# A change to a kernel

A Trainium2 kernel in raw Bass. Each change is traced through the code before it is run; then its result is given, and at the end why.

## The inputs

From the reference program:

~~~python
D_MODEL = 1024
BATCH = 1
SEQ = 256
DEPTH = 2
CHUNK = 64
Q_BLOCK = 128
HEAD_DIM = 64
N_HEADS_TOTAL = D_MODEL // HEAD_DIM
N_HEADS_B = N_HEADS_TOTAL // 4
N_HEADS_A = (N_HEADS_TOTAL - N_HEADS_B) // 2
N_HEADS_C = N_HEADS_TOTAL - N_HEADS_A - N_HEADS_B
DIFF_QK_DIM = HEAD_DIM // 2
DIFF_V_DIM = HEAD_DIM
WIDTH_A = N_HEADS_A * HEAD_DIM
WIDTH_B = N_HEADS_B * DIFF_V_DIM
WIDTH_C = N_HEADS_C * HEAD_DIM
B_QK_WIDTH = N_HEADS_B * 2 * DIFF_QK_DIM
D_MIX = WIDTH_A + WIDTH_B + WIDTH_C
IN_COLS = 3 * WIDTH_A + 2 * B_QK_WIDTH + WIDTH_B + 3 * WIDTH_C
LEFT_CHUNKS = 8
BAND = (LEFT_CHUNKS + 1) * CHUNK
REL_CLIP = 128
D_FF = 2816
NORM_EPS = 1e-6
NEG_INF = -1e30
FFN_RESIDUAL_WEIGHT = 0.5
MEM_LEN = 256
NSA_HEADS = 8
NSA_GROUPS = 2
NSA_HEAD_DIM = 64
CMP_BLOCK = 32
CMP_STRIDE = 16
CMP_HIDDEN = 4 * NSA_HEAD_DIM
SEL_BLOCK = 64
N_SEL = 16
WINDOW = 512
NSA_QBLOCK = 64
FORCE_SCORE = 1e4
GLA_HEADS = 4
GLA_HEAD_DK = 64
GLA_HEAD_DV = 128
GLA_RANK = 16
GLA_TAU = 16.0
def setup_inputs(seed=0):
    out = dict(first_inputs(seed))
    for name, value in second_inputs(seed + 1).items():
        if name != "x":
            out[name + "_2"] = value
    return out
def setup_inputs(seed=0):
    import zlib
    import numpy as np
    out = dict(_drawn_inputs(seed))
    spreads = {}
    factors = {'diff_lambda_q1': 3.687,
     'diff_lambda_k1': 8.0,
     'mem_2': 2.956,
     'ln_mix_2': 8.0,
     'b_merge_2': 8.0,
     'nsa_q_norm_2': 8.0,
     'nsa_k_norm_2': 8.0,
     'cmp_pe_2': 30.772,
     'gla_b_gate_2': 8.0,
     'gla_norm_2': 8.0,
     'mem_norm_2': 8.0,
     'mem_w_kv_2': 2.824,
     'mem_q_norm_2': 8.0,
     'mem_k_norm_2': 8.0,
     'ln_mlp_2': 5.934}
    for name, (base, spread) in spreads.items():
        noise = np.random.default_rng([zlib.crc32(name.encode()), seed]).standard_normal(out[name].shape)
        drawn = base * np.exp(spread * noise) if base else spread * noise
        out[name] = jnp.asarray(drawn.astype(out[name].dtype))
    for name, factor in factors.items():
        out[name] = (out[name] * factor).astype(out[name].dtype)
    return out
~~~

## The kernel

This version passes the check below. Parts that the changes do not touch are left out, as marked.

~~~python
import math
from collections import Counter
from contextlib import ExitStack
from dataclasses import dataclass
from typing import Any
import numpy as np
import concourse.bass as bass
from concourse import mybir
F32 = mybir.dt.float32
F32R = mybir.dt.float32r
I32 = mybir.dt.int32
ALU = mybir.AluOpType
ACT = mybir.ActivationFunctionType
AX = mybir.AxisListType
P = 128
S = 256
MT = S // P
D = 1024
KD = D // P
L = 2
EPS = 1e-6
BIG = 1e30
HUGE = 3e38
PIECE = 1024
RING = 4
AHEAD = 3
D_FF = 2816
FFN_STRIPS = D_FF // 256
# ... lines 29 to 34 left out
MLP_STRIPS = 4096 // 512
N_CMP = 15
PIECES2 = 2 * 4 + 13 * 4 + 8 + 12 + KD + MLP_STRIPS * 8
PIECES = L * (PIECES1 + PIECES2)
LEVELS = (128, 64, 32, 16, 8, 4, 2, 1)
SCORE, TURNED, OUT = (4, 5), 6, 7
SEG = ((0, P), (P, S))
BLOCKS = (0, P, 2 * P)
HEAD_COL = {"stick": QKV_C, "band": QKV_A}
# ... lines 44 to 48 left out
    def between(n=1):
        for _ in range(n):
            if work:
                order.append(work.pop(0))
    diff = [("qk", "diff")] + [("unit", "diff", t) for t in range(10)] + [("diff_norm", i) for i in range(3)]
    stick = [("qk", "stick")] + [("unit", "stick", t) for t in range(8)]
    band = [("qk", "band")] + [("unit", "band", t) for t in range(8)]
# ... lines 56 to 64 left out
    ready = lambda: sum(s in order for s in (("diff_norm", 2),)) + sum(
        ("unit", k, t) in order for k in ("stick", "band") for t in (3, 5, 7))
# ... lines 67 to 77 left out
    def between(n=1):
        for _ in range(n):
            if work:
                order.append(work.pop(0))
# ... lines 82 to 157 left out
def f32(a):
    return a.bitcast(F32)
def flat(a):
    return a.rearrange("p a b -> p (a b)")
# ... lines 162 to 190 left out
        hi=sb("hi", [P, RING, PIECE], F32R),
        lo=sb("lo", [P, RING, PIECE], F32R),
        x=sb("x", [P, MT, D]),
        h_hi=sb("h_hi", [P, KD, S], F32R),
        h_lo=sb("h_lo", [P, KD, S], F32R),
# ... lines 196 to 198 left out
        memkv=sb("memkv", [P, MT, 1024]),
# ... lines 200 to 206 left out
        psum=stack.enter_context(nc.psum_tensor("psum", [P, 8, 512], F32)),
# ... lines 208 to 216 left out
        self.ident = consts[:, 0:128]
# ... lines 218 to 229 left out
        self.work_post = tiles(big[:, 4096:6144])
        self.x_cells = (cell(2), cell(2), cell(2))
        self.scale = self.x_cells[2]
        self.f_cells = (cell(2), cell(2), cell(2), cell(2))
        self.eps = cell(1)
        self.inv_freq = cell(8)
        self.pre1 = special[:, 1024:1048].rearrange("p (i k) -> p i k", i=3)
        self.pre2 = special[:, 5536:5560].rearrange("p (i k) -> p i k", i=3)
# ... lines 238 to 244 left out
        self.post = [big[:, 6144 + 1024 * i:7168 + 1024 * i] for i in range(3)]
        self.band = big[:, 9216:10752].rearrange("p (h k) -> p h k", h=NA)
        self.alibi = special[:, 0:1024].rearrange("p (h k) -> p h k", h=NB)
        self.lam_in = special[:, 1056:1184].rearrange("p (i k) -> p i k", i=4)
        self.lam_c = special[:, 1184:1186]
        self.subln = special[:, 1216:1280]
        self.lam_t = special[:, 1280:1312]
# ... lines 252 to 254 left out
        self.lams = cell(8)
# ... lines 256 to 280 left out
        self.merged = self.merge[:, :, 2 * D:3 * D]
# ... lines 282 to 326 left out
        slot = c % RING
        if c >= RING:
            sp.wait_ge(sem["lo"], c - RING + 1)
        sp.dma_start(M.raw[:, slot, :], M.T["stream"][c]).then_inc(landed[slot], 16)
def pool_program(M, sem):
    pool = M.nc.gpsimd
    for c in range(PIECES):
        slot = c % RING
        pool.wait_ge(sem["hi"], c + 1)
        pool.tensor_tensor(M.lo[:, slot, :], M.raw[:, slot, :], f32(M.hi[:, slot, :]),
                           ALU.subtract).then_inc(sem["lo"], 1)
def pe_program(M, V, sem):
    pe, psum, hi, lo = M.nc.tensor, M.psum, M.hi, M.lo
    h_hi, h_lo, y_hi, y_lo, soft, qT, kT = M.h_hi, M.h_lo, M.y_hi, M.y_lo, M.soft, M.qT, M.kT
    n = Counter()
    free = {0: None, 1: None, "turned": None, "out": None}
    def nxt(name, k=1):
        n[name] += k
        return n[name]
    def wait_free(bank):
        if free[bank]:
            pe.wait_ge(sem[free[bank][0]], free[bank][1])
    def product(out, lhs_hi, lhs_lo, rhs_hi, rhs_lo, start, stop):
        pe.matmul(out, lhs_hi, rhs_hi, start=start, stop=False)
        pe.matmul(out, lhs_hi, rhs_lo, start=False, stop=False)
        return pe.matmul(out, lhs_lo, rhs_hi, start=False, stop=stop)
    def strip_piece(c, j, a_hi, a_lo, bank, feats=None):
# ... lines 354 to 360 stand in the diff
                w = slice(i * 512, i * 512 + 512)
                t = product(psum[:, bank + m, :], a_hi[:, k, m * P:m * P + P], a_lo[:, k, m * P:m * P + P],
                            hi[:, slot, w], lo[:, slot, w], k == 0, k == KD - 1)
        t.then_inc(sem["used"], 1)
    def rows_tile(c, m, kt, a_hi, a_lo, bank, start, stop):
        slot = c % RING
        for i in range(2):
            w = slice(i * 512, i * 512 + 512)
            t = product(psum[:, bank + 2 * m + i, :], a_hi[:, kt, m * P:m * P + P], a_lo[:, kt, m * P:m * P + P],
                        hi[:, slot, w], lo[:, slot, w], start, stop)
        return t
    def rows(c, kt, a_hi, a_lo, bank, start, stop=False):
        pe.wait_ge(sem["lo"], c + 1)
        for m in range(MT):
            t = rows_tile(c, m, kt, a_hi, a_lo, bank, start, stop)
        t.then_inc(sem["used"], 1)
    def last_rows(c, kt, n_kt, a_hi, a_lo, bank):
        for m in range(MT):
            for i in range(n_kt):
                if m == 0:
                    pe.wait_ge(sem["lo"], c + i + 1)
                t = rows_tile(c + i, m, kt + i, a_hi, a_lo, bank, False, i == n_kt - 1)
                if m:
# ... lines 384 to 413 stand in the diff
                for m in range(MT):
# ... lines 415 to 421 stand in the diff
            project(c, s)
            pe.wait_ge(sem["ylo"], s)
            for i in range(kts):
                rows(c + 4 + i, i, y_hi, y_lo, 4, s == n0 + 1 and i == 0)
            turn(s)
            c += 4 + kts
        pe.wait_ge(sem["ylo"], n0 + strips)
        last_rows(c, 0, kts, y_hi, y_lo, 4)
        return c + kts
    def turn_qk(kind):
        for col_n, (src, col, _, _) in enumerate(V.qk_jobs(kind, M)):
# ... lines 433 to 452 left out
    def causal_score(slot, q, k, ready):
        pe.wait_ge(sem["qk"], ready)
        wait_free(slot)
        bank = SCORE[slot]
# ... lines 457 to 463 stand in the diff
            keys = (m + 1) * P
# ... lines 465 to 510 left out
        for step in mix1_order():
            what = step[0]
            if what == "strip":
# ... lines 514 to 520 stand in the diff
                turn_qk(step[1])
                turned_qk[step[1]] = n["qk"]
            elif what == "unit":
                kind, t = step[1:]
                units = 8 if kind == "diff" else 6
                if t < units:
# ... lines 527 to 530 left out
                    else:
                        half = slice(64 * (t % 2), 64 * (t % 2) + 64)
# ... lines 533 to 556 left out
            elif what == "rows":
# ... lines 558 to 562 left out
                rows(c0 + 24 + i, kt, y_hi, y_lo, 0, i == 0)
            elif what == "last_rows":
# ... lines 565 to 571 stand in the diff
            strip_c[i] = at
            at += 8 if name == "cmp" else 4
        branch_c = {2: at, 1: at + 4, 0: at + 8}
# ... lines 575 to 737 left out
        for step in mix2_order():
            what = step[0]
            if what == "strip":
# ... lines 741 to 743 left out
                    evicted(i)
# ... lines 745 to 756 stand in the diff
                    evicted(9)
                    pe.wait_ge(sem["wlo"], 2 * layer + 2)
                cc = strip_c[9] + 4 * kv + j
                pe.wait_ge(sem["lo"], cc + 1)
# ... lines 761 to 766 left out
                t.then_inc(sem["used"], 1)
# ... lines 768 to 815 left out
            elif what == "rows":
# ... lines 817 to 820 left out
                if b == 1 and i == 0:
                    pe.wait_ge(sem["branch"], 4 * layer + 2)
                if b == 0 and i == 0:
                    pe.wait_ge(sem["branch"], 4 * layer + 4)
                pe.wait_ge(sem["y2lo"], 10 * layer + Y2_EVENT[4 * b + i])
                rows(branch_c[b] + i, 4 * b + i, y_hi, y_lo, 0, i == 0, i == 3)
# ... lines 827 to 853 stand in the diff
    y_hi, soft = M.y_hi, M.soft
    n = Counter()
    pturn = {0: None, 1: None}
    def nxt(name, k=1):
        n[name] += k
        return n[name]
    def own(instruction):
        instruction.then_inc(sem["act"], 1)
        act.wait_ge(sem["act"], nxt("act"))
    def load(target, source, name="par", **how):
        act.dma_start(target, source, **how).then_inc(sem[name], 16)
# ... lines 865 to 872 stand in the diff
            act.wait_ge(sem["used"], c - RING + 1)
        act.activation(M.hi[:, slot, :], M.raw[:, slot, :], ACT.Copy).then_inc(sem["hi"], 1)
    def rsqrt(cells):
# ... lines 876 to 878 left out
        act.activation(y, t, ACT.Exp, scale=-0.5).then_inc(sem["guess"], 1)
        return nxt("rstd")
    def row_scale(src, scratch, cells):
        for m in range(MT):
# ... lines 883 to 921 stand in the diff
        act_s = V.work_act[:, :, 0:width]
        def project(c, s):
            for j in range(4):
                round_piece(c + j + AHEAD)
            act.wait_ge(sem["used"], c + 4)
            if s == n0:
                act.wait_ge(sem["rstd"], rstd)
            if s:
                act.wait_ge(sem["prod"], s)
            for m in range(MT):
                t = act.activation(act_s[:, m, :], psum[:, m, 0:width], ACT.Silu if gated else ACT.Relu,
                                   scale=V.scale[:, m:m + 1])
            t.then_inc(sem["silu"], 1)
        def turn(c, s):
            act.wait_ge(sem["turned"], s + 1)
            act.wait_ge(sem["used"], c)
            act.activation(flat(y_hi[:, 0:kts, :]), flat(psum[:, 2:2 + kts // 2, :]), ACT.Copy).then_inc(sem["yhi"], 1)
        project(c, n0)
        c += 4
        turn(c, n0)
        for s in range(n0 + 1, n0 + strips):
            project(c, s)
            for i in range(kts):
                round_piece(c + 4 + i + AHEAD)
            c += 4 + kts
# ... lines 947 to 954 stand in the diff
            act.activation(target, psum[:, SCORE[i % 2], 0:S], ACT.Copy, scale=scale).then_inc(sem["qk"], 1)
    def exponentials(slot, segments):
        prob = soft[:, slot, 0, :]
        mn, total = V.stat[slot][0:2]
        for i, (col, width) in enumerate(segments):
            w = slice(col, col + width)
            act.wait_ge(sem["mn"], nxt("mn"))
            t = act.activation(prob[:, w], prob[:, w], ACT.Exp, scale=-1.0, bias=mn[:, i:i + 1],
                               accum_out=total[:, i:i + 1])
        t.then_inc(sem["exp"], 1)
    def high_part(out, src, done, name, scale=1.0):
        act.wait_ge(sem[done[0]], done[1])
        act.activation(out, src, ACT.Copy, scale=scale).then_inc(sem[name], 1)
    def take(dst, bank, y, done):
        for m in range(MT):
# ... lines 970 to 977 stand in the diff
# ... lines 978 to 983 left out
        for step in mix1_order():
# ... lines 985 to 990 stand in the diff
                act.wait_ge(sem["rstd"], rstd)
                take(V.z1[:, :, i * 512:i * 512 + 512], 2, V.scale, f"z{i}")
            elif what == "qk":
                turn_qk(step[1])
            elif what == "unit":
# ... lines 996 to 1014 left out
                if kind == "stick" and 0 <= t - 1 < units:
                    w = soft[:, (t - 1) % 2, 1, 0:384]
                    act.wait_ge(sem["logw"], nxt("logw"))
                    act.activation(w, w, ACT.Exp).then_inc(sem["w"], 1)
            elif what == "diff_norm" and step[1] == 0:
                rsqrt(V.ob_cells)
            elif what == "diff_norm" and step[1] == 2:
                high_part(flat(y_hi[:, 3:5, :]), psum[:, TURNED, :], ("obt", layer + 1), "y1hi")
# ... lines 1023 to 1030 stand in the diff
        for i, name in enumerate(names):
            strip_c[i] = at
            at += 8 if name == "cmp" else 4
        branch_c = {2: at, 1: at + 4, 0: at + 8}
        m_rstd = 0
        def squares(src, scratch, ss):
            for m in range(MT):
                for h in range(4):
                    t = act.activation(scratch[:, m, P * h:P * h + P], src[:, m, P * h:P * h + P], ACT.Square,
                                       accum_out=ss[:, 4 * m + h:4 * m + h + 1])
            t.then_inc(sem["ss"], 1)
# ... lines 1042 to 1070 left out
                t.then_inc(sem["ss"], 1)
# ... lines 1072 to 1076 left out
        for step in mix2_order():
# ... lines 1078 to 1088 left out
                    act.wait_ge(sem["used"], strip_c[i] + 4)
                    act.wait_ge(sem["rstd"], max(rstd, m_rstd))
                    take(V.dests[name], 2 * (i % 2), V.m_cells[2] if name == "mk" else V.scale, "z_" + name)
                elif name == "gr":
                    act.wait_ge(sem["used"], strip_c[i] + 4)
# ... lines 1094 to 1165 left out
            elif what == "branch":
# ... lines 1167 to 1180 stand in the diff
        load(M.special[:, 0:1024], T["special1"])
        load(V.lam_in, T["lams"][layer].partition_broadcast(P))
# ... lines 1183 to 1206 left out
    for c in range(AHEAD):
        round_piece(c)
    act.wait_ge(sem["angles"], 1)
# ... lines 1210 to 1246 stand in the diff
    dve, psum, x = M.nc.vector, M.psum, M.x
# ... lines 1248 to 1251 left out
    def nxt(name, k=1):
        n[name] += k
        return n[name]
# ... lines 1255 to 1257 left out
    def own(instruction):
        instruction.then_inc(sem["dve"], 1)
        dve.wait_ge(sem["dve"], nxt("dve"))
# ... lines 1261 to 1266 left out
        dve.tensor_tensor(y, y, t, ALU.mult).then_inc(sem["rstd"], 1)
        return nxt("rstd")
    def root(cells, width):
        ss = cells[0]
# ... lines 1271 to 1305 stand in the diff
        act_s, prod_s = V.work_act[:, :, 0:width], V.work_prod[:, :, 0:width]
        for s in range(n0, n0 + strips):
            dve.wait_ge(sem["silu"], s + 1)
            if s:
                dve.wait_ge(sem["turned"], s)
            if s == n0:
                dve.wait_ge(sem["rstd"], rstd)
            if gated:
                for m in range(MT):
                    t = dve.scalar_tensor_tensor(prod_s[:, m, :], psum[:, m, width:2 * width], V.scale[:, m:m + 1],
                                                 act_s[:, m, :], ALU.mult, ALU.mult)
            else:
                t = dve.tensor_tensor(prod_s, act_s, act_s, ALU.mult)
            t.then_inc(sem["prod"], 1)
            dve.wait_ge(sem["yhi"], s + 1)
            dve.tensor_tensor(flat(y_lo[:, 0:kts, :]), flat(psum[:, 2:2 + kts // 2, :]), f32(flat(y_hi[:, 0:kts, :])),
                              ALU.subtract).then_inc(sem["ylo"], 1)
            if once and s == n0:
                once()
# ... lines 1325 to 1336 stand in the diff
    def minima(slot, tables, segments):
# ... lines 1338 to 1359 left out
    def take(dst, bank, y, done):
        for m in range(MT):
# ... lines 1362 to 1376 stand in the diff
        def score(kind, u):
# ... lines 1378 to 1443 left out
                dve.wait_ge(sem["rstd"], n["ob"])
# ... lines 1445 to 1449 left out
        for step in mix1_order():
            what = step[0]
            if what == "take" and step[1] % 2 == 0:
                i = step[1]
# ... lines 1454 to 1459 stand in the diff
                if t < units:
# ... lines 1461 to 1467 left out
                if kind == "stick" and 0 <= t - 1 < units:
# ... lines 1469 to 1478 stand in the diff
        dve.tensor_tensor(tmps[1], x2, sin, ALU.mult)
# ... lines 1480 to 1483 left out
    def mix2(layer, c0, rstd):
        names = STRIPS2
        strip_c, at = {}, c0
# ... lines 1487 to 1489 left out
        branch_c = {2: at, 1: at + 4, 0: at + 8}
        m_rstd = 0
        merges = 0
        done = {}
# ... lines 1494 to 1527 left out
                dve.wait_ge(sem["rstd"], done["prep"])
# ... lines 1529 to 1547 left out
                dve.wait_ge(sem["ss"], nxt("ss"))
                done["mq"] = root(V.cells8, P)
            elif i == 1:
                dve.wait_ge(sem["ss"], nxt("ss"))
# ... lines 1552 to 1554 left out
                dve.wait_ge(sem["rstd"], done["mk"])
# ... lines 1556 to 1566 left out
                dve.wait_ge(sem["rstd"], done["mq"])
# ... lines 1568 to 1598 left out
                dve.wait_ge(sem["ss"], nxt("ss"))
                done["gla"] = root(V.cells8, P)
            elif i == 3:
                dve.wait_ge(sem["rstd"], done["gla"])
# ... lines 1603 to 1679 left out
                dve.wait_ge(sem["rstd"], r)
# ... lines 1681 to 1729 left out
        def nsa_unit(t):
# ... lines 1731 to 1748 left out
            elif t < NSA_UNITS:
# ... lines 1750 to 1763 stand in the diff
                features(V.pre2[:, 2, :], y_hi, y_lo, (4, 5, 6, 7))
                dve.wait_ge(sem["ss"], nxt("ss"))
                m_rstd = root(V.m_cells, D)
            elif what == "take":
                i = step[1]
                name = names[i]
                if name in ("nk", "mv", "z3", "gv"):
                    dve.wait_ge(sem["used"], strip_c[i] + 4)
                    dve.wait_ge(sem["rstd"], max(rstd, m_rstd))
                    take(V.dests[name], 2 * (i % 2), V.m_cells[2] if name == "mv" else V.scale, "z_" + name)
                elif name == "merge":
                    cols = slice(512 * merges, 512 * merges + 512)
                    merges += 1
                    dve.wait_ge(sem["used"], strip_c[i] + 4)
# ... lines 1778 to 1787 left out
                dve.wait_ge(sem["used"], strip_c[9] + 8)
# ... lines 1789 to 1809 left out
                nsa_unit(step[1])
# ... lines 1811 to 1828 stand in the diff
    own(dve.tensor_copy(V.pos_f, V.pos_i))
# ... lines 1830 to 1838 left out
    rest = 2 * math.pi - 6.28125
# ... lines 1840 to 1843 left out
    for _ in range(2):
        own(dve.tensor_scalar(turns, angf, math.pi, -2 * math.pi, ALU.is_gt, ALU.mult))
        own(dve.tensor_tensor(angf, angf, turns, ALU.add))
        own(dve.tensor_scalar(turns, angf, -math.pi, 2 * math.pi, ALU.is_lt, ALU.mult))
# ... lines 1848 to 1873 stand in the diff
        M = memory(nc, T, stack)
        V = Views(M)
        sem = {name: stack.enter_context(nc.semaphore("s_" + name)) for name in SEMAPHORES}
        landed = [stack.enter_context(nc.semaphore(f"s_landed{i}")) for i in range(RING)]
# ... lines 1878 to 1895 left out
    both = np.concatenate([gate.reshape(D, FFN_STRIPS, 256), up.reshape(D, FFN_STRIPS, 256)], 2).reshape(D, -1)
# ... lines 1897 to 1913 left out
        before = np.concatenate([ks, kw, kc, vc, q, mq, gr, vs, vw, g, gl, pad, gq, gk, gv], 1)
# ... lines 1915 to 1946 left out
    for i, half in enumerate(LEVELS[1:]):
# ... lines 1948 to 1962 left out
    band = a["rel_bias"][:, :, rel]
# ... lines 1964 to 1967 left out
        "pre1": for_next(np.stack([by_tile(a[n]) for n in ("ffn1_pre_g", "mix_pre_g", "ffn2_pre_g")], 2)),
# ... lines 1969 to 1972 left out
        "pre2": for_next(np.stack([by_tile(a[n]) for n in ("ln_mix_2", "ln_mlp_2", "mem_norm_2")], 2)),
# ... lines 1974 to 1992 left out
~~~

## The check

Each version is built for the chip and then run in the instruction-level simulator with its race detector on. The run must end, and the outputs must be finite and agree with the reference within bounds. A version can fail by a data race, a semaphore race, a deadlock, NaN or inf, wrong values, a read of memory that it has not written, or a refusal by the build. The simulator fills memory that was never written with NaN and refuses most reads of bytes that still belong to an earlier tile.

## Change 1, to the kernel above

~~~diff
--- before.py
+++ after.py
@@ -354,7 +354,7 @@
         pe.wait_ge(sem["lo"], c + 1)
         slot = c % RING
         if feats is not None:
-            pe.wait_ge(sem["xlo"], 4 * feats + j + 1)
+            pe.wait_ge(sem["xlo"], 8 * feats + 4 + j + 1)
         for i in range(2):
             k = 2 * j + i
             for m in range(MT):
@@ -384,30 +384,52 @@
                     t.then_inc(sem["used"], 1)
             if m == 0:
                 t.then_inc(sem["f"], 1)
-    def features(src, banks, ready, until):
+    def turned_tile(src, m, pairs, banks, ready, until):
+        f = n["feats"]
+        for pair in pairs:
+            if ready and pair % 2 == 0:
+                pe.wait_ge(sem[ready], until + 2 * m + pair // 2 + 1)
+            if m:
+                pe.wait_ge(sem["xlo"], 8 * f + pair + 1)
+            for i in range(2):
+                k = 2 * pair + i
+                t = pe.transpose(psum[:, banks[pair], i * P:i * P + P], src[:, m, k * P:k * P + P], V.ident)
+            t.then_inc(sem["xt"], 1)
+    def features(src, banks):
         for m in range(MT):
-            if ready:
-                pe.wait_ge(sem[ready], until + m)
-            for pair, bank in enumerate(banks):
-                for i in range(2):
-                    k = 2 * pair + i
-                    t = pe.transpose(psum[:, bank, i * S + m * P:i * S + m * P + P], src[:, m, k * P:k * P + P],
-                                     V.ident)
+            turned_tile(src, m, range(4), banks, None, 0)
+        n["feats"] += 1
+    def enter(src, banks, ready, until, c, tile_piece, pair_of):
+        f = n["feats"]
+        turned_tile(src, 0, range(4), banks, ready, until)
+        for m in range(MT):
+            for j in range(4):
+                pe.wait_ge(sem["lo"], c + j + 1)
+                pe.wait_ge(sem["xlo"], 8 * f + 4 * m + pair_of(j) + 1)
+                t = tile_piece(c + j, m, j)
                 if m:
-                    t.then_inc(sem["xt"], 1)
+                    t.then_inc(sem["used"], 1)
+                elif j in (1, 2):
+                    turned_tile(src, 1, range(2 * j - 2, 2 * j), banks, ready, until)
         n["feats"] += 1
-        return n["feats"] - 1
-    def x_features(banks):
+    def strip_tile(c, m, j):
+        slot = c % RING
+        for i in range(2):
+            k, w = 2 * j + i, slice(i * 512, i * 512 + 512)
+            t = product(psum[:, m, :], h_hi[:, k, m * P:m * P + P], h_lo[:, k, m * P:m * P + P],
+                        hi[:, slot, w], lo[:, slot, w], k == 0, k == KD - 1)
+        return t
+    def enter_stage(c, banks):
         stage = n["stage"]
         n["stage"] += 1
-        return features(M.x, banks, "x" if stage else None, 2 * stage - 1)
-    def feed_forward(c, strips, gated, n0, feats):
+        enter(M.x, banks, "x" if stage else None, 4 * (stage - 1), c, strip_tile, lambda j: j)
+    def feed_forward(c, strips, gated, n0):
         kts = 2 if gated else 4
-        def project(c, s, feats=None):
+        def project(c, s):
             if s:
                 pe.wait_ge(sem["prod"], s)
             for j in range(4):
-                strip_piece(c + j, j, h_hi, h_lo, 0, feats)
+                strip_piece(c + j, j, h_hi, h_lo, 0)
         def turn(s):
             pe.wait_ge(sem["prod"], s + 1)
             for i in range(kts):
@@ -415,7 +437,6 @@
                     t = pe.transpose(psum[:, 2 + i // 2, (i % 2) * S + m * P:(i % 2) * S + m * P + P],
                                      V.work_prod[:, m, i * P:i * P + P], V.ident)
             t.then_inc(sem["turned"], 1)
-        project(c, n0, feats)
         turn(n0)
         c += 4
         for s in range(n0 + 1, n0 + strips):
@@ -457,7 +478,7 @@
         pe.matmul(psum[:, bank, 0:P], q[:, 0:P], k[:, 0:P], start=True, stop=True)
         pe.matmul(psum[:, bank, P:P + S], q[:, P:S], k, start=True, stop=True).then_inc(sem["score"], 1)
         free[slot] = ("mn", nxt("mn", 2))
-    def mix1(layer, c0, feats):
+    def mix1(layer, c0):
         turned_qk = {}
         def diff_score(u):
             h, m, slot = u // 2, u % 2, u % 2
@@ -514,7 +535,8 @@
                 i, j = step[1:]
                 if i > 1 and j == 0:
                     pe.wait_ge(sem[f"z{i - 2}"], layer + 1)
-                strip_piece(c0 + 4 * i + j, j, h_hi, h_lo, 2 * (i % 2), None if i else feats)
+                if i:
+                    strip_piece(c0 + 4 * i + j, j, h_hi, h_lo, 2 * (i % 2))
             elif what == "qk":
                 for i in {"diff": (0,), "stick": (1, 2, 3), "band": (3, 4, 5)}[step[1]]:
                     pe.wait_ge(sem[f"z{i}"], layer + 1)
@@ -565,7 +587,7 @@
                 pe.wait_ge(sem["y1lo"], 7 * layer + Y1_EVENT[OUT_ORDER[-1]])
                 last_rows(c0 + 24 + KD - 2, OUT_ORDER[-2], 2, y_hi, y_lo, 0)
         return c0 + 24 + KD
-    def mix2(layer, c0, feats):
+    def mix2(layer, c0):
         names = STRIPS2
         strip_c, at = {}, c0
         for i, name in enumerate(names):
@@ -745,12 +767,11 @@
                 a_hi, a_lo = (y_hi, y_lo) if name in ("mk", "mv") else (h_hi, h_lo)
                 if name == "mk" and j == 0:
                     pe.wait_ge(sem["par"], 16 * (8 * L + 9 * (layer + 1)))
-                given = {"nk": feats, "mk": n["feats"] - 1}.get(name)
-                strip_piece(strip_c[i] + j, j, a_hi, a_lo, 2 * (i % 2), given)
+                if i:
+                    strip_piece(strip_c[i] + j, j, a_hi, a_lo, 2 * (i % 2), n["feats"] - 1 if name == "mk" else None)
             elif what == "memory_in":
                 pe.wait_ge(sem["mem_in"], 16 * layer + 16)
-                pe.wait_ge(sem["xlo"], 4 * feats + 4)
-                features(M.memkv, (4, 5, 6, 7), None, 0)
+                features(M.memkv, (4, 5, 6, 7))
             elif what == "cmp":
                 kv, j = step[1:]
                 if kv == 0 and j == 0:
@@ -827,27 +848,28 @@
             elif what == "last_branch":
                 pe.wait_ge(sem["y2lo"], 10 * layer + Y2_EVENT[3])
                 last_rows(branch_c[0] + 2, 2, 2, y_hi, y_lo, 0)
-                feats = features(V.merged, (4, 5, 6, 7), "merged", 2 * layer + 1)
                 c = branch_c[0] + 4
-                for i in range(KD - 2):
-                    if i % 2 == 0:
-                        pe.wait_ge(sem["xlo"], 4 * feats + i // 2 + 1)
-                    if i == 0:
-                        pe.wait_ge(sem["merged"], 2 * layer + 2)
-                    rows(c + i, i, h_hi, h_lo, 0, i == 0)
-                pe.wait_ge(sem["xlo"], 4 * feats + 4)
+                enter(V.merged, (4, 5, 6, 7), "merged", 4 * layer, c,
+                      lambda cc, m, j: rows_tile(cc, m, j, h_hi, h_lo, 0, j == 0, False), lambda j: j // 2)
+                for i in range(4, KD - 2):
+                    rows(c + i, i, h_hi, h_lo, 0, False)
                 last_rows(c + KD - 2, KD - 2, 2, h_hi, h_lo, 0)
                 c += KD
         return c
     pe.wait_ge(sem["const"], 32)
     c = 0
     for layer in range(L):
-        c = feed_forward(c, FFN_STRIPS, True, 2 * layer * FFN_STRIPS, x_features((2, 3, 4, 5)))
-        c = mix1(layer, c, x_features((2, 3, 4, 5)))
-        c = feed_forward(c, FFN_STRIPS, True, (2 * layer + 1) * FFN_STRIPS, x_features((4, 5, 6, 7)))
+        enter_stage(c, (2, 3, 4, 5))
+        c = feed_forward(c, FFN_STRIPS, True, 2 * layer * FFN_STRIPS)
+        enter_stage(c, (2, 3, 4, 5))
+        c = mix1(layer, c)
+        enter_stage(c, (4, 5, 6, 7))
+        c = feed_forward(c, FFN_STRIPS, True, (2 * layer + 1) * FFN_STRIPS)
     for layer in range(L):
-        c = mix2(layer, c, x_features((2, 3, 4, 5)))
-        c = feed_forward(c, MLP_STRIPS, False, 4 * FFN_STRIPS + layer * MLP_STRIPS, x_features((4, 5, 6, 7)))
+        enter_stage(c, (2, 3, 4, 5))
+        c = mix2(layer, c)
+        enter_stage(c, (4, 5, 6, 7))
+        c = feed_forward(c, MLP_STRIPS, False, 4 * FFN_STRIPS + layer * MLP_STRIPS)
     assert c == PIECES
 def act_program(M, V, sem, landed):
     act, psum, T = M.nc.scalar, M.psum, M.T
@@ -865,8 +887,9 @@
     def exp_and_ln():
         act.preload_act_table_set("natural_log_exp_and_others")
     def round_piece(c):
-        if c >= PIECES:
+        if c >= PIECES or c < n["rounded"]:
             return
+        n["rounded"] = c + 1
         slot = c % RING
         act.wait_ge(landed[slot], 16 * (c // RING + 1))
         if c >= RING:
@@ -883,39 +906,51 @@
             t = act.activation(scratch[:, m, :], src[:, m, :], ACT.Square, accum_out=cells[0][:, m:m + 1])
         t.then_inc(sem["ss"], 1)
         return rsqrt(cells)
-    def features(gain, out_hi, banks):
+    def features(gain, out_hi, banks, between=None):
         f = n["feats"]
         n["feats"] += 1
-        for pair, bank in enumerate(banks):
-            act.wait_ge(sem["xt"], 4 * f + pair + 1)
-            for i in range(2):
-                k = 2 * pair + i
-                t = act.activation(out_hi[:, k, :], psum[:, bank, i * S:i * S + S], ACT.Copy,
-                                   scale=1.0 if gain is None else gain[:, k:k + 1])
-            t.then_inc(sem["xhi"], 1)
+        for m in range(MT):
+            toks = slice(m * P, m * P + P)
+            for pair, bank in enumerate(banks):
+                act.wait_ge(sem["xt"], 8 * f + 4 * m + pair + 1)
+                for i in range(2):
+                    k = 2 * pair + i
+                    t = act.activation(out_hi[:, k, toks], psum[:, bank, i * P:i * P + P], ACT.Copy,
+                                       scale=1.0 if gain is None else gain[:, k:k + 1])
+                t.then_inc(sem["xhi"], 1)
+            if m == 0 and between:
+                between()
         return f
-    def x_features(gain, banks):
-        f = features(gain, M.h_hi, banks)
-        act.wait_ge(sem["x"], 2 * n["stage"])
+    def x_features(gain, banks, between=None):
+        f = features(gain, M.h_hi, banks, between)
+        act.wait_ge(sem["x"], 4 * n["stage"])
         n["stage"] += 1
         return f, row_scale(M.x, V.work_sq, V.x_cells)
-    def add_norm(bank, m, done):
-        ss, _, t, y = (a[:, m:m + 1] for a in V.f_cells)
+    def row_squares(bank, m, done):
         act.wait_ge(sem[done[0]], done[1])
         act.activation(V.work_sq[:, m, :], flat(psum[:, bank + 2 * m:bank + 2 * m + 2, :]), ACT.Square,
-                       accum_out=ss).then_inc(sem["fss"], 1)
-        act.wait_ge(sem["fss"], nxt("fss"))
+                       accum_out=V.f_cells[0][:, m:m + 1]).then_inc(sem["fss"], 1)
+        nxt("fss")
+    def row_guess(m):
+        ss, _, t, y = (a[:, m:m + 1] for a in V.f_cells)
+        act.wait_ge(sem["fss"], n["fss"])
         own(act.activation(t, ss, ACT.Ln, scale=1.0 / D, bias=V.eps))
         act.activation(y, t, ACT.Exp, scale=-0.5).then_inc(sem["fguess"], 1)
     def last_rows(c, n_kt, bank, norm):
         round_piece(c + AHEAD)
         f = nxt("f")
         if norm:
-            add_norm(bank, 0, ("f", f))
+            row_squares(bank, 0, ("f", f))
+            row_guess(0)
         for i in range(1, n_kt):
             round_piece(c + i + AHEAD)
         if norm:
-            add_norm(bank, 1, ("used", c + n_kt))
+            row_squares(bank, 1, ("used", c + n_kt))
+        def between():
+            if norm:
+                row_guess(1)
+            round_piece(c + n_kt + AHEAD)
+        return between
     def feed_forward(c, strips, gated, n0, rstd):
         kts = 2 if gated else 4
         width = kts * P
@@ -947,8 +982,7 @@
             turn(c, s)
         if gated:
             exp_and_ln()
-        last_rows(c, kts, 4, gated)
-        return c + kts
+        return c + kts, last_rows(c, kts, 4, gated)
     def turn_qk(kind):
         for i, (_, _, target, scale) in enumerate(V.qk_jobs(kind, M)):
             act.wait_ge(sem["qkt"], nxt("qkt"))
@@ -970,8 +1004,6 @@
             t = act.activation(dst[:, m, :], psum[:, bank + m, 0:dst.shape[2]], ACT.Copy, scale=y[:, m:m + 1])
         t.then_inc(sem[done], 1)
     def mix1(layer, c0, rstd):
-        act.wait_ge(sem["lamp"], layer + 1)
-        act.activation(V.lams[:, 2:4], V.lams[:, 0:2], ACT.Exp).then_inc(sem["lame"], 1)
         def stick_logs(u):
             slot = u % 2
             a = soft[:, slot, 0, 0:384]
@@ -985,6 +1017,9 @@
             what = step[0]
             if what == "strip":
                 round_piece(c0 + 4 * step[1] + step[2] + AHEAD)
+            elif what == "take" and step[1] == 0:
+                act.wait_ge(sem["lamp"], layer + 1)
+                act.activation(V.lams[:, 2:4], V.lams[:, 0:2], ACT.Exp).then_inc(sem["lame"], 1)
             elif what == "take" and step[1] % 2:
                 i = step[1]
                 act.wait_ge(sem["used"], c0 + 4 * i + 4)
@@ -1023,8 +1058,8 @@
             elif what == "rows":
                 round_piece(c0 + 24 + step[1] + AHEAD)
             elif what == "last_rows":
-                last_rows(c0 + 24 + KD - 2, 2, 0, True)
-        return c0 + 24 + KD
+                rest = last_rows(c0 + 24 + KD - 2, 2, 0, True)
+        return c0 + 24 + KD, rest
     def mix2(layer, c0, rstd):
         names = STRIPS2
         strip_c, at = {}, c0
@@ -1167,14 +1202,14 @@
                 if step[1:] == (2, 0):
                     exp_and_ln()
             elif what == "last_branch":
-                last_rows(branch_c[0] + 2, 2, 0, False)
+                rest = last_rows(branch_c[0] + 2, 2, 0, False)
                 c = branch_c[0] + 4
-                features(None, M.h_hi, (4, 5, 6, 7))
+                features(None, M.h_hi, (4, 5, 6, 7), rest)
                 for i in range(KD - 2):
                     round_piece(c + i + AHEAD)
-                last_rows(c + KD - 2, 2, 0, False)
+                rest = last_rows(c + KD - 2, 2, 0, False)
                 c += KD
-        return c
+        return c, rest
     def layer1_loads(layer):
         for i in range(3):
             load(V.post[i], T["post1"][layer, i].partition_broadcast(P))
@@ -1210,37 +1245,37 @@
     act.activation(V.trig_flat, V.hid[0][:, 0:48], ACT.Sin).then_inc(sem["act"], 1)
     n["act"] += 1
     act.wait_ge(sem["const"], 32)
-    c = 0
+    c, rest = 0, None
     for layer in range(L):
         exp_and_ln()
         act.wait_ge(sem["pre1"], 16 * layer + 16)
-        _, rstd = x_features(V.pre1[:, 0, :], (2, 3, 4, 5))
+        _, rstd = x_features(V.pre1[:, 0, :], (2, 3, 4, 5), rest)
         layer1_loads(layer)
-        c = feed_forward(c, FFN_STRIPS, True, 2 * layer * FFN_STRIPS, rstd)
-        _, rstd = x_features(V.pre1[:, 1, :], (2, 3, 4, 5))
-        c = mix1(layer, c, rstd)
-        f, rstd = x_features(V.pre1[:, 2, :], (4, 5, 6, 7))
-        act.wait_ge(sem["xlo"], 4 * f + 4)
+        c, rest = feed_forward(c, FFN_STRIPS, True, 2 * layer * FFN_STRIPS, rstd)
+        _, rstd = x_features(V.pre1[:, 1, :], (2, 3, 4, 5), rest)
+        c, rest = mix1(layer, c, rstd)
+        f, rstd = x_features(V.pre1[:, 2, :], (4, 5, 6, 7), rest)
+        act.wait_ge(sem["xlo"], 8 * f + 8)
         if layer + 1 < L:
             load(V.pre1, T["pre1"][layer + 1], "pre1")
-        c = feed_forward(c, FFN_STRIPS, True, (2 * layer + 1) * FFN_STRIPS, rstd)
+        c, rest = feed_forward(c, FFN_STRIPS, True, (2 * layer + 1) * FFN_STRIPS, rstd)
     for layer in range(L):
         exp_and_ln()
         act.wait_ge(sem["pre2"], 16 * layer + 16)
-        f, rstd = x_features(V.pre2[:, 0, :], (2, 3, 4, 5))
+        f, rstd = x_features(V.pre2[:, 0, :], (2, 3, 4, 5), rest)
         if layer == 0:
             load(V.masks_flat, T["masks"], "masks")
             load_mem()
         layer2_loads(layer)
-        c = mix2(layer, c, rstd)
-        f, rstd = x_features(V.pre2[:, 1, :], (4, 5, 6, 7))
-        act.wait_ge(sem["xlo"], 4 * f + 4)
+        c, rest = mix2(layer, c, rstd)
+        f, rstd = x_features(V.pre2[:, 1, :], (4, 5, 6, 7), rest)
+        act.wait_ge(sem["xlo"], 8 * f + 8)
         if layer + 1 < L:
             load(V.pre2, T["pre2"][layer + 1], "pre2")
             load_mem()
-        c = feed_forward(c, MLP_STRIPS, False, 4 * FFN_STRIPS + layer * MLP_STRIPS, rstd)
+        c, rest = feed_forward(c, MLP_STRIPS, False, 4 * FFN_STRIPS + layer * MLP_STRIPS, rstd)
     assert c == PIECES
-    act.wait_ge(sem["x"], 2 * (L * 5))
+    act.wait_ge(sem["x"], 4 * (L * 5))
     act.dma_start(T["out"].rearrange("b (m p) d -> p (b m) d", p=P), M.x[:, :, :]).then_inc(sem["stored"], 16)
     act.wait_ge(sem["stored"], 16)
 def dve_program(M, V, sem):
@@ -1271,35 +1306,57 @@
         dve.tensor_scalar(ss, ss, 1.0 / width, EPS, ALU.mult, ALU.add).then_inc(sem["var"], 1)
         nxt("var")
         return rsqrt(cells)
-    def features(gain, out_hi, out_lo, banks):
-        for pair, bank in enumerate(banks):
-            dve.wait_ge(sem["xhi"], nxt("xhi"))
-            for i in range(2):
-                k = 2 * pair + i
-                t = dve.scalar_tensor_tensor(out_lo[:, k, :], psum[:, bank, i * S:i * S + S],
-                                             1.0 if gain is None else gain[:, k:k + 1], f32(out_hi[:, k, :]),
-                                             ALU.mult, ALU.subtract)
-            t.then_inc(sem["xlo"], 1)
-    def x_features(gain, banks):
-        features(gain, M.h_hi, M.h_lo, banks)
+    def features(gain, out_hi, out_lo, banks, between=None):
+        for m in range(MT):
+            toks = slice(m * P, m * P + P)
+            for pair, bank in enumerate(banks):
+                dve.wait_ge(sem["xhi"], nxt("xhi"))
+                if gain is None:
+                    both = slice(2 * pair, 2 * pair + 2)
+                    t = dve.tensor_tensor(out_lo[:, both, toks],
+                                          psum[:, bank, 0:S].rearrange("p (i t) -> p i t", i=2),
+                                          f32(out_hi[:, both, toks]), ALU.subtract)
+                else:
+                    for i in range(2):
+                        k = 2 * pair + i
+                        t = dve.scalar_tensor_tensor(out_lo[:, k, toks], psum[:, bank, i * P:i * P + P],
+                                                     gain[:, k:k + 1], f32(out_hi[:, k, toks]), ALU.mult,
+                                                     ALU.subtract)
+                t.then_inc(sem["xlo"], 1)
+            if m == 0 and between:
+                between()
+    def x_features(gain, banks, between=None):
+        features(gain, M.h_hi, M.h_lo, banks, between)
         dve.wait_ge(sem["ss"], nxt("ss"))
         return root(V.x_cells, D)
-    def add_norm(gain, bank, m):
-        f = flat(psum[:, bank + 2 * m:bank + 2 * m + 2, :])
-        ss, v, t, y = (a[:, m:m + 1] for a in V.f_cells)
+    def row_gain(gain, bank, m, scaled, done):
+        ss, v = (a[:, m:m + 1] for a in V.f_cells[0:2])
+        dve.wait_ge(sem[done[0]], done[1])
+        if m:
+            dve.wait_ge(sem["fss"], n["fss"] + 1)
+        own(dve.tensor_tensor(flat(psum[:, scaled:scaled + 2, :]), flat(psum[:, bank + 2 * m:bank + 2 * m + 2, :]),
+                              gain, ALU.mult))
         dve.wait_ge(sem["fss"], nxt("fss"))
-        dve.tensor_scalar(v, ss, 1.0 / D, EPS, ALU.mult, ALU.add)
-        dve.tensor_tensor(V.work_post[:, m, :], f, gain, ALU.mult).then_inc(sem["dve"], 1)
-        dve.wait_ge(sem["dve"], nxt("dve"))
+        own(dve.tensor_scalar(v, ss, 1.0 / D, EPS, ALU.mult, ALU.add))
+    def row_add(m, scaled):
+        v, t, y = (a[:, m:m + 1] for a in V.f_cells[1:4])
         dve.wait_ge(sem["fguess"], nxt("fguess"))
-        own(dve.scalar_tensor_tensor(t, v, y, y, ALU.mult, ALU.mult))
-        own(dve.scalar_tensor_tensor(y, t, 3.0, y, ALU.subtract, ALU.mult))
-        dve.scalar_tensor_tensor(x[:, m, :], V.work_post[:, m, :], y, x[:, m, :], ALU.mult,
-                                 ALU.add).then_inc(sem["x"], 1)
+        own(dve.tensor_scalar(t, y, v, y, ALU.mult, ALU.mult))
+        own(dve.tensor_scalar(y, t, 3.0, y, ALU.subtract, ALU.mult))
+        for half in range(2):
+            w = slice(512 * half, 512 * half + 512)
+            dve.scalar_tensor_tensor(x[:, m, w], psum[:, scaled + half, :], y, x[:, m, w], ALU.mult,
+                                     ALU.add).then_inc(sem["x"], 1)
+    def add_norm(gain, bank, scaled, f, last):
+        row_gain(gain, bank, 0, scaled, ("f", f))
+        row_add(0, scaled)
+        row_gain(gain, bank, 1, bank + 2, ("used", last))
+        return lambda: row_add(1, bank + 2)
     def add_plain(bank, m, done):
         dve.wait_ge(sem[done[0]], done[1])
-        dve.tensor_tensor(x[:, m, :], x[:, m, :], flat(psum[:, bank + 2 * m:bank + 2 * m + 2, :]),
-                          ALU.add).then_inc(sem["x"], 1)
+        for half in range(2):
+            w = slice(512 * half, 512 * half + 512)
+            dve.tensor_tensor(x[:, m, w], x[:, m, w], psum[:, bank + 2 * m + half, :], ALU.add).then_inc(sem["x"], 1)
     def feed_forward(c, strips, gated, n0, rstd, gain, once=None):
         kts = 2 if gated else 4
         width = kts * P
@@ -1325,12 +1382,9 @@
         c += 4 * strips + kts * strips
         f = nxt("f")
         if gated:
-            add_norm(gain, 4, 0)
-            add_norm(gain, 4, 1)
-        else:
-            add_plain(4, 0, ("f", f))
-            add_plain(4, 1, ("used", c))
-        return c
+            return c, add_norm(gain, 4, 0, f, c)
+        add_plain(4, 0, ("f", f))
+        return c, lambda: add_plain(4, 1, ("used", c))
     def low_part(out, src, high, name_hi, name_lo):
         dve.wait_ge(sem[name_hi], nxt(name_hi))
         dve.tensor_tensor(out, src, f32(high), ALU.subtract).then_inc(sem[name_lo], 1)
@@ -1362,15 +1416,6 @@
             t = dve.tensor_scalar(dst[:, m, :], psum[:, bank + m, 0:dst.shape[2]], y[:, m:m + 1], None, ALU.mult)
         t.then_inc(sem[done], 1)
     def mix1(layer, c0, rstd):
-        own(dve.tensor_scalar(V.band, V.band, -1.0, None, ALU.mult))
-        dve.memset(V.band[0:64, :, 192:256], BIG)
-        for i in range(2):
-            own(dve.tensor_tensor_reduce(V.lam_t, V.lam_in[:, 2 * i, :], V.lam_in[:, 2 * i + 1, :], 1.0, 0.0,
-                                         ALU.mult, ALU.add, V.lams[:, i:i + 1]))
-        dve.tensor_scalar(V.subln, V.subln, V.lam_c[:, 1:2], None, ALU.mult).then_inc(sem["lamp"], 1)
-        dve.wait_ge(sem["lame"], layer + 1)
-        own(dve.tensor_tensor(V.lams[:, 4:5], V.lams[:, 3:4], V.lams[:, 2:3], ALU.subtract))
-        own(dve.tensor_tensor(V.lams[:, 5:6], V.lams[:, 4:5], V.lam_c[:, 0:1], ALU.subtract))
         minus_lam = V.lams[:, 5:6]
         o3 = V.ob.rearrange("p (g d) -> p g d", d=64)
         q3 = V.ob2.rearrange("p (g d) -> p g d", d=64)
@@ -1454,6 +1499,10 @@
                 dve.wait_ge(sem["used"], c0 + 4 * i + 4)
                 dve.wait_ge(sem["rstd"], rstd)
                 take(V.z1[:, :, i * 512:i * 512 + 512], 0, V.scale, f"z{i}")
+                if i == 0:
+                    dve.wait_ge(sem["lame"], layer + 1)
+                    own(dve.tensor_tensor(V.lams[:, 4:5], V.lams[:, 3:4], V.lams[:, 2:3], ALU.subtract))
+                    own(dve.tensor_tensor(V.lams[:, 5:6], V.lams[:, 4:5], V.lam_c[:, 0:1], ALU.subtract))
             elif what == "unit":
                 kind, t = step[1:]
                 units = 8 if kind == "diff" else 6
@@ -1469,10 +1518,8 @@
                     late(t - 1)
             elif what == "diff_norm":
                 diff_norm(step[1])
-        nxt("f")
-        add_norm(V.post[1], 0, 0)
-        add_norm(V.post[1], 0, 1)
-        return c0 + 24 + KD
+        c = c0 + 24 + KD
+        return c, add_norm(V.post[1], 0, 6, nxt("f"), c)
     def rotate(q4, cos, sin, tmps):
         x1, x2 = q4[..., 0:8], q4[..., 8:16]
         dve.tensor_tensor(tmps[0], x1, cos, ALU.mult)
@@ -1750,14 +1797,20 @@
                 j, b, g = (t - 1) // 4, (t - 1) // 2 % 2, (t - 1) % 2
                 at = (1 + b) * 8 + 2 * j + g
                 normalise(t % 2, SEG, [V.gates[:, m, at:at + 1] for m in range(MT)])
-        def branch(b, m, gated, name):
+        def branch(b, m):
             g = V.merge[:, m, b * D:b * D + D]
             dve.wait_ge(sem["sigmoid"], 6 * layer + 2 * (2 - b) + m + 1)
             t = dve.tensor_tensor(g, g, flat(psum[:, 2 * m:2 * m + 2, :]), ALU.mult)
-            if b != 2:
-                own(t)
-                t = dve.tensor_tensor(V.merged[:, m, :], V.merged[:, m, :], g, ALU.add)
-            t.then_inc(sem[name], 1)
+            if b == 2:
+                t.then_inc(sem["branch"], 1)
+                return
+            own(t)
+            if b == 1:
+                dve.tensor_tensor(V.merged[:, m, :], V.merged[:, m, :], g, ALU.add).then_inc(sem["branch"], 1)
+                return
+            for half in range(2):
+                w = slice(512 * half, 512 * half + 512)
+                dve.tensor_tensor(V.merged[:, m, w], V.merged[:, m, w], g[:, w], ALU.add).then_inc(sem["merged"], 1)
         for step in mix2_order():
             what = step[0]
             if what == "memory_in":
@@ -1811,18 +1864,17 @@
             elif what == "branch":
                 b, m = step[1:]
                 dve.wait_ge(sem["used"], branch_c[b] + 4)
-                branch(b, m, None, "branch")
+                branch(b, m)
             elif what == "last_branch":
                 c = branch_c[0] + 4
                 dve.wait_ge(sem["f"], nxt("f"))
-                branch(0, 0, None, "merged")
-                dve.wait_ge(sem["used"], c)
-                branch(0, 1, None, "merged")
-                features(None, M.h_hi, M.h_lo, (4, 5, 6, 7))
-                c += KD
+                branch(0, 0)
+                def second_tile():
+                    dve.wait_ge(sem["used"], c)
+                    branch(0, 1)
+                features(None, M.h_hi, M.h_lo, (4, 5, 6, 7), second_tile)
                 add_plain(0, 0, ("f", nxt("f")))
-                add_plain(0, 1, ("used", c))
-        return c
+        return c + KD, lambda: add_plain(0, 1, ("used", c + KD))
     dve.memset(M.small[:, 500:503], 0.0).then_inc(sem["dve"], 1)
     n["dve"] += 1
     dve.wait_ge(sem["rot"], 80)
@@ -1848,26 +1900,34 @@
         own(dve.tensor_tensor(angf, angf, turns, ALU.add))
     dve.memset(V.eps, EPS)
     dve.tensor_scalar(angf, angf, 3.1415925, -3.1415925, ALU.min, ALU.max).then_inc(sem["angles"], 1)
-    def scale_gains(layer):
+    def scale_tables(layer):
         dve.wait_ge(sem["par"], 16 * 8 * (layer + 1))
         for i, weight in enumerate((0.5, 1.0, 0.5)):
             t = dve.tensor_scalar(V.post[i], V.post[i], weight / -2, None, ALU.mult)
         own(t)
-    c = 0
+        own(dve.tensor_scalar(V.band, V.band, -1.0, None, ALU.mult))
+        dve.memset(V.band[0:64, :, 192:256], BIG)
+        for i in range(2):
+            own(dve.tensor_tensor_reduce(V.lam_t, V.lam_in[:, 2 * i, :], V.lam_in[:, 2 * i + 1, :], 1.0, 0.0,
+                                         ALU.mult, ALU.add, V.lams[:, i:i + 1]))
+        dve.tensor_scalar(V.subln, V.subln, V.lam_c[:, 1:2], None, ALU.mult).then_inc(sem["lamp"], 1)
+    c, rest = 0, None
     for layer in range(L):
         dve.wait_ge(sem["pre1"], 16 * layer + 16)
-        rstd = x_features(V.pre1[:, 0, :], (2, 3, 4, 5))
-        c = feed_forward(c, FFN_STRIPS, True, 2 * layer * FFN_STRIPS, rstd, V.post[0], lambda: scale_gains(layer))
-        rstd = x_features(V.pre1[:, 1, :], (2, 3, 4, 5))
-        c = mix1(layer, c, rstd)
-        rstd = x_features(V.pre1[:, 2, :], (4, 5, 6, 7))
-        c = feed_forward(c, FFN_STRIPS, True, (2 * layer + 1) * FFN_STRIPS, rstd, V.post[2])
+        rstd = x_features(V.pre1[:, 0, :], (2, 3, 4, 5), rest)
+        c, rest = feed_forward(c, FFN_STRIPS, True, 2 * layer * FFN_STRIPS, rstd, V.post[0],
+                               lambda: scale_tables(layer))
+        rstd = x_features(V.pre1[:, 1, :], (2, 3, 4, 5), rest)
+        c, rest = mix1(layer, c, rstd)
+        rstd = x_features(V.pre1[:, 2, :], (4, 5, 6, 7), rest)
+        c, rest = feed_forward(c, FFN_STRIPS, True, (2 * layer + 1) * FFN_STRIPS, rstd, V.post[2])
     for layer in range(L):
         dve.wait_ge(sem["pre2"], 16 * layer + 16)
-        rstd = x_features(V.pre2[:, 0, :], (2, 3, 4, 5))
-        c = mix2(layer, c, rstd)
-        rstd = x_features(V.pre2[:, 1, :], (4, 5, 6, 7))
-        c = feed_forward(c, MLP_STRIPS, False, 4 * FFN_STRIPS + layer * MLP_STRIPS, rstd, None)
+        rstd = x_features(V.pre2[:, 0, :], (2, 3, 4, 5), rest)
+        c, rest = mix2(layer, c, rstd)
+        rstd = x_features(V.pre2[:, 1, :], (4, 5, 6, 7), rest)
+        c, rest = feed_forward(c, MLP_STRIPS, False, 4 * FFN_STRIPS + layer * MLP_STRIPS, rstd, None)
+    rest()
     assert c == PIECES
 def build(nc, T):
     with ExitStack() as stack:
~~~

### Trace

1. The diff, in order.
   - PE `strip_piece`: the `xlo` target becomes `8*feats+4+j+1`.
   - PE `turned_tile`, `features`, `enter`, `strip_tile`, `enter_stage`: input transposes are split by 128-token tile. Semaphores are `lo`, `xt`, `xlo`, `x`, `merged`, `used`; banks are 2-5 or 4-7, plus 0 and 1 in `strip_tile`.
   - PE `feed_forward`, `mix1`, `mix2`: the first strip moves to `enter`, and the memory features lose a wait.
   - PE `last_branch`: `enter` handles four rows, then `rows` for 4 and 5, then `last_rows`. The old `xlo` waits go.
   - ACT: `round_piece` skips repeats, `features` runs per tile with `between`, `add_norm` is split, and `lame` moves.
   - DVE: `features` runs per tile, and `row_gain`/`row_add` scale in PSUM. `x` and `merged` get two increments per tile, lambda and band set-up moves to `scale_tables`, and tails return as `rest`.

2. Counts per stage. `turned_tile` emits four `xt` per tile, 8 per feature set, and ACT waits `8*f+4*m+pair+1`. DVE emits eight `xlo`. For `x`, `row_add` and `add_plain` each give two per tile, 4 per stage. Stage 1 waits `until+2*m+pair//2+1` with `until=0`: 1, 2, 3, 4. ACT waits `4*stage`, and the final wait is 40 for ten stages. `merged` in layer 1 starts at 4, with targets 5 to 8. The counts agree.

3. Can the first stage hang on piece 3? ACT has rounded pieces 0, 1, 2 and `rest` is None. PE at m=0 does j=0, j=1, then pairs 0 and 1 of tile 1, j=2, then pairs 2 and 3, and only then waits `lo>=4`. All eight `xt` are therefore emitted first. ACT finishes `x_features` and reaches `round_piece(3)` in `project`. No cycle exists. In later stages `rest` rounds piece c+3 between the tiles; it needs `used>=c`, already given by the previous `last_rows`. DVE's `rest` needs `fguess`, which ACT issues in its own `between` after tile 0.

4. Are scaled values in PSUM overwritten early? After a gated feed-forward, `add_norm(gain, 4, 0, f, c)` puts tile 0 in banks 0,1 and tile 1 in place in 6,7. The next transposes use 2-5. All four tile-0 pairs precede `strip_tile`, and pair 2 waits for the second `x` half, so banks 0,1 have been read before bank 0 is written. After mix1, scaled=6: tile 0 sits in 6,7, pair 2 writes bank 6 after both halves are read, and tile 1 stays in 2,3. These close through `x`.

5. What of ACT and DVE at tile 0? ACT `row_squares` waits `f` and reads banks 4,5. DVE `row_gain` with m=0 also waits only `f` and reads 4,5; the `fss` wait ahead of the read is `if m:`. Both reads can overlap. The Trainium skill's PSUM page says that two engines on one bank and quadrant collide even read against read. There is no data dependency between these reads, and whether the detector reports such a pair is not shown. This remains a possible bank conflict.

6. New DVE operands. `tensor_scalar(t, y, v, y, ...)` takes two [P,1] fp32 scalars and computes v*y*y, as before; then (t-3)*y. `row_gain` has one PSUM input, one SBUF input and fp32 PSUM output, which is legal. `tensor_tensor` in `features` has output [P,2,128], PSUM 256 columns rearranged to [P,2,128], and an SBUF high part of the same shape. Legal.

7. Moved tables. `scale_tables` keeps `par>=128*(layer+1)` before reading the tables, then releases `lamp`. ACT waits `lamp` at the first take, and DVE waits `lame` there before forming `lams[:,4:6]`. The count is one per layer on each. Whether every table view stays free of intermediate users rests on left-out lines.

8. Does normal `enter_stage` cover all features? `pair_of(j)=j`; at m=1, j=3 the wait is `8f+8`. Both tiles and all pairs are complete, so later strips are safe. The memory strip `mk` waits `8*feats+4+j+1`, at j=3 `8*feats+8`. Also covered.

9. Does the merged `enter` cover all features? Here `pair_of(j)=j//2`. For layer 0 with feature set f:
   - m=0: waits are 8f+1, 8f+1, 8f+2, 8f+2.
   - `turned_tile(src,1,...)` at j=1 waits 8f+1, 8f+2, and at j=2 waits 8f+3, 8f+4. These cover all of tile 0.
   - m=1: 8f+5, 8f+5, 8f+6, 8f+6. This covers pairs 0 and 1, k=0..3.

   Next comes `for i in range(4, KD - 2): rows(c + i, i, h_hi, h_lo, 0, False)`. `rows` waits only `lo`. At i=4, m=1, `rows_tile` reads `h_hi[:,4,128:256]` and `h_lo[:,4,128:256]`. Those belong to pair 2 of tile 1, whose low part completes at `xlo=8f+7`. The highest wait made is 8f+6.

10. Could `lo>=c+5` order it indirectly? Pool makes that after `hi` of piece c+4. ACT's `rest` rounds c+3, and piece c+4 comes from `round_piece(c+1+AHEAD)`, after `features(None, M.h_hi, ...)`. So `h_hi` of tile 1, pairs 2 and 3, is written earlier on ACT, and the high half is ordered. The low half is written by DVE after it waits `xhi`. ACT does not wait for `xlo` before rounding c+4; its other waits are `landed` and `used>=c+1`, a PE increment. Pool waits only `hi`. No link from DVE's last two `xlo` increments reaches PE.

11. Do the following rows repair this? i=5 reads the same pair, again without a wait. `last_rows(c+6, 6, 2, ...)` waits only `lo`, then reads `h_lo[:,6:8]` at m=1, whose increment is 8f+8. The removed `pe.wait_ge(sem["xlo"], 4 * feats + 4)` has no successor. `merged>=4*layer+4`, waited before the tile-1 transposes of pairs 2 and 3, comes from DVE before these subtracts, so it does not cover them.

12. Weighing. The `h_lo` write on DVE and the third matmul's read on PE are unordered in both mix2 layers on every schedule; timing may leave the values right, but nothing orders them. The tile-0 double read of step 5 comes earlier and, if counted, falls under the same heading. No hang or count fault was found. The forecast is a data race on `h_lo` in `last_branch`.

Verdict before the run: it fails with a data race (chance of passing: 4 in 100).

### Result

The version failed with a data race.

~~~text
PsumBankConflict: PSUM bank conflict (core 0): Activation READ(psum) and the earlier DVE READ(psum) both use PSUM bank 4, partitions 0-31, and nothing orders them: the earlier instruction is DVE instruction #88 and engine Activation is only synchronized with DVE instructions through #87.
Prior Instruction I-17389 : DVE TensorTensor wait:S[s_f]>=1 out=[dt.float32@psum_set:[[4096, 128], [1, 1024]]] in=[dt.float32@psum_set+2048:[[4096, 128], [1, 1024]], dt.float32@big_set+6144:[[12904, 128], [1, 1024]]] op=AluOpType.mult  update:S[s_dve]++1
Current Instruction I-13839 : ACT Activation wait:S[s_f]>=1 out=[dt.float32@big_set+2048:[[12904, 128], [1, 1024]], dt.float32@small_set+6:[[512, 128], [1, 1]]] in=[dt.float32@psum_set+2048:[[4096, 128], [1, 1024]], 0, 1, 0] func=ActivationFunctionType.Square  update:S[s_fss]++1
~~~

## Trying a fix

Step 5 found this: DVE #88, the `row_gain` multiply, and ACT's `row_squares` both read bank 4 after only `s_f`>=1. DVE must wait `fss` at m=0 too. Steps 9 to 11 hold as well: `last_branch` needs `xlo` waits before pairs 2 and 3.

~~~diff
--- before.py
+++ after.py
@@ -852,6 +852,8 @@
                 enter(V.merged, (4, 5, 6, 7), "merged", 4 * layer, c,
                       lambda cc, m, j: rows_tile(cc, m, j, h_hi, h_lo, 0, j == 0, False), lambda j: j // 2)
+                pe.wait_ge(sem["xlo"], 8 * n["feats"] - 1)
                 for i in range(4, KD - 2):
                     rows(c + i, i, h_hi, h_lo, 0, False)
+                pe.wait_ge(sem["xlo"], 8 * n["feats"])
                 last_rows(c + KD - 2, KD - 2, 2, h_hi, h_lo, 0)
                 c += KD
@@ -1333,6 +1335,5 @@
         ss, v = (a[:, m:m + 1] for a in V.f_cells[0:2])
         dve.wait_ge(sem[done[0]], done[1])
-        if m:
-            dve.wait_ge(sem["fss"], n["fss"] + 1)
+        dve.wait_ge(sem["fss"], n["fss"] + 1)
         own(dve.tensor_tensor(flat(psum[:, scaled:scaled + 2, :]), flat(psum[:, bank + 2 * m:bank + 2 * m + 2, :]),
                               gain, ALU.mult))
~~~

ACT's square signals `fss` without needing DVE's multiply, so the earlier wait orders the reads and closes no cycle. After `enter`, `n["feats"]` is f+1, so the new targets are 8f+7 and 8f+8; all tile-1 transposes were issued at j=1 and j=2, so DVE can reach both counts. No count changes. The remaining risk is another bank or table conflict behind the first one, notably in the left-out lines around the memory features and the moved tables. Chance of passing: 84 in 100.

The patched version passed the check.

The pass confirms the two edits together: the bank conflict is gone and nothing behind it failed. It does not show that the `xlo` waits were needed, since no run had the `fss` edit alone; the patched version was not run on a chip. The patch cures the fault. It gives up the overlap of ACT's square with DVE's multiply on tile 0, and leaves the later `nxt("fss")` wait redundant.

## Why change 1 failed

The deciding rule, stated by the Trainium skill's PSUM page, is that ScalarE and VectorE may not access one bank and quadrant at once, reads included. It gives ScalarE-read with VectorE-read as raising `PSUM_COLLISION`, mostly with wrong data, so a chip is exposed whenever the reads overlap. Before the change, `add_norm` waited for `fss`, the increment of ACT's finished Square, before its multiply read the bank.

The trace in hindsight. The forecast of a failure was right, but its lead cause was not the reported one. Step 5 found the real pair, then left it as "a possible bank conflict" because "whether the detector reports such a pair is not shown"; the message settles that it does. Step 12 rightly says that the double read comes earlier, yet it settles on "The forecast is a data race on `h_lo` in `last_branch`". The second fault of steps 9 to 11 recounts correctly: highest wait 8f+6, needed 8f+7 and 8f+8. No run reported it. Step 7 leaves the table views to left-out lines.

To carry over. When a change lets a second engine start on a PSUM bank from the same semaphore that starts the first, and both touch the same quadrant of it, check that the two accesses are ordered even if both only read. When a bulk wait is replaced by per-tile waits, compare the highest wait made with the last increment the later readers need, unless something else orders them.
